# A change to a kernel

A Trainium2 kernel in raw Bass. Each change is traced through the code before it is run; then its result is given, and at the end why.

## The inputs

From the reference program:

~~~python
D_MODEL = 1024
BATCH = 1
SEQ = 256
DEPTH = 2
HEAD_DIM = 128
MOBA_HEADS = 4
RET_HEADS = 4
MOBA_BLOCK = 256
MOBA_TOPK = 3
MOBA_QCHUNK = 32
RET_CHUNK = 128
CONV_WIDTH = 3
PEER_HEADS = 8
PEER_NKEYS = 128
PEER_NEXPERTS = PEER_NKEYS * PEER_NKEYS
PEER_TOPK = 16
PEER_DKEY = 256
PEER_TOKCHUNK = 128
ROPE_THETA = 10000.0
EPS = 1e-6
N_EVEN = (DEPTH + 1) // 2
N_ODD = DEPTH // 2
MOBA_W = MOBA_HEADS * HEAD_DIM
RET_W = RET_HEADS * HEAD_DIM
EVEN_SPLITS = (MOBA_W, MOBA_W, MOBA_W, RET_W, RET_W, RET_W, RET_W)
EVEN_IN = sum(EVEN_SPLITS)
EVEN_OUT_IN = MOBA_W + RET_W
DEPTH_2 = 1
N_META = 16
BLOCK = 128
PAD_FRONT = BLOCK - N_META
HEAD_DIM_2 = 64
FOX_HEADS = 8
SWA_Q_HEADS = 8
SWA_KV_HEADS = 2
WINDOW = 128
N_BUCKETS = 32
MAX_DISTANCE = 128
D_FF = 2816
NEG = -1e30
FORGET_BIAS_INIT = 2.0
FOX_W = FOX_HEADS * HEAD_DIM_2
SWA_QW = SWA_Q_HEADS * HEAD_DIM_2
SWA_KVW = SWA_KV_HEADS * HEAD_DIM_2
D_IN = 3 * FOX_W + FOX_HEADS + SWA_QW + 2 * SWA_KVW + 2 * D_MODEL
def setup_inputs(seed=0):
    out = dict(first_inputs(seed))
    for name, value in second_inputs(seed + 1).items():
        if name != "x":
            out[name + "_2"] = value
    return out
def setup_inputs(seed=0):
    import zlib
    import numpy as np
    out = dict(_drawn_inputs(seed))
    spreads = {}
    factors = {'norm_ffn': 4.555,
     'forget_bias_2': 38.912,
     'fox_q_norm_2': 3.734,
     'fox_k_norm_2': 4.102,
     'swa_q_norm_2': 5.887,
     'swa_k_norm_2': 5.759,
     'swa_sinks_2': 8.0}
    for name, (base, spread) in spreads.items():
        noise = np.random.default_rng([zlib.crc32(name.encode()), seed]).standard_normal(out[name].shape)
        drawn = base * np.exp(spread * noise) if base else spread * noise
        out[name] = __import__('jax').numpy.asarray(drawn.astype(out[name].dtype))
    for name, factor in factors.items():
        out[name] = (out[name] * factor).astype(out[name].dtype)
    return out
~~~

## The kernel

This version passes the check below. Parts that the changes do not touch are left out, as marked.

~~~python
from contextlib import ExitStack
import numpy as np
import concourse.bass as bass
from concourse import mybir
ALU = mybir.AluOpType
ACT = mybir.ActivationFunctionType
AX = mybir.AxisListType
F32 = mybir.dt.float32
F32R = mybir.dt.float32r
F16 = mybir.dt.float16
U32 = mybir.dt.uint32
P = 128
D = 1024
K = D // P
S = 256
META = 16
TA = META + S
# ... lines 18 to 22 left out
HEADS = 4
RING = 4
AHEAD = 2
HELD = 40
HALF = 64
NKEYS = 128
PH = 8
TOPK = 16
GATE_SCALE = 2.0 ** 15
CANDS = 4 * TOPK + 4 * (TOPK - 4)
CHUNKS = NKEYS
# ... lines 34 to 88 left out
             ("proj", 12), ("mean", 10), ("proj", 13), ("mean", 11), ("swaval", 0), ("mean", 12), ("mean", 13)]
MIX_IN = [j for kind, j0 in MIX_ITEMS for j in {"proj": [j0], "val": [QK2 + 2 * j0, QK2 + 2 * j0 + 1], "swaval": [QK2 + 4]}.get(kind, [])]
ATT_ITEMS = attention_items(2 * FOXH * NT)
# ... lines 92 to 100 stand in the diff
for _j in range(16):
    QUERY_ITEMS.append(("query", _j))
    if _j == 5:
        QUERY_ITEMS.append(("rstd", 0))
# ... lines 105 to 111 stand in the diff
    if _l == 1:
        STAGES += [("odd", len(ODD_ITEMS)), ("oddout", K)]
    STAGES += [(f"norm{2 * _l + 1}", 1), (f"query{_l}", len(QUERY_ITEMS))]
    for _x, (_kind, _e, _h, _steps) in enumerate(SEGMENTS):
        if _x == 1:
            STAGES += [(f"turn{_l}", 2)]
        STAGES += [(f"expert{_l}.{_x}", _steps * ITEMS_OF[_kind])]
# ... lines 119 to 127 left out
def plan_slots():
    slots, base = [], {}
    def linear(name, items, kinds, array, first=0):
        base[name] = len(slots)
        n = first
        for i, (kind, j) in enumerate(items):
            if kind in kinds:
                last = items.index(("lastval", j)) if ("lastval", j) in items and kind == "val" else i
# ... lines 136 to 140 left out
        base[name] = len(slots)
# ... lines 142 to 155 left out
        for x, (kind, e, h, steps) in enumerate(SEGMENTS):
# ... lines 157 to 189 left out
ARENA = (HELD + HALF) * S
# ... lines 191 to 193 left out
        self.sem, self.n = sem, 0
    def up(self):
        self.n += 1
        return 1
def build(nc, a):
    with ExitStack() as ctx:
        def sb(name, shape, dt=F32):
            return ctx.enter_context(nc.sbuf_tensor(name, shape, dt))
        def sem(name):
            return ctx.enter_context(nc.semaphore(name))
        stream = sb("stream", [P, K, TA])
        normed_parts = [sb(f"normed_{x}", [P, K * TA + P - META], F32R) for x in ("hi", "lo")]
        normed_hi, normed_lo = [x[:, 0:K * TA].rearrange("p (k t) -> p k t", k=K) for x in normed_parts]
        ring = sb("ring", [P, RING, D])
        ring_hi = sb("ring_hi", [P, RING, D], F32R)
        ring_lo = sb("ring_lo", [P, RING, D], F32R)
        const = sb("const", [P, N_CONST])
        rstd = sb("rstd", [P, TA])
        lead_gain = sb("lead_gain", [P, 2, K])
        desk = sb("desk", [P, 3 * 2 * (P + 4 * HALF)])
        normed = desk[:, 0:K * TA].rearrange("p (k t) -> p k t", k=K)
        product = sb("product", [P, 2, S])
        sub_keys = desk[:, 0:16 * NKEYS].rearrange("p (h e) -> p h e", e=NKEYS)
# ... lines 217 to 224 stand in the diff
        square_sum = gate_b.rearrange("p k t -> p (k t)")[:, 0:TA]
        square = gate_b.rearrange("p k t -> p (k t)")[:, TA:3 * TA].rearrange("p (b t) -> p b t", b=2)
        by_token = desk[:, 0:NT * D].rearrange("p (t d) -> p t d", t=NT)
        spare = gate_b.rearrange("p k t -> p (k t)")[:, 3 * TA:3 * TA + S]
        gate2 = [desk[:, 0:K * S].rearrange("p (k t) -> p k t", k=K), gate_b]
        picks = sb("picks", [P, 4, S], F16)
        gate_rest = rstd[:, 0:S]
        keys4 = sb("keys4", [P, NKEYS, 4], F16)
        small = sb("small", [P, 16])
        ranks = sb("ranks", [P, TOPK, 4], F16)
        with nc.sbuf_tensor("arena", [P, ARENA], F32) as arena:
            pass
        arena_parts = sb("arena_parts", [P, ARENA], F32R)
        acc = ctx.enter_context(nc.psum_tensor("acc", [P, 4, 512], F32))
        work = ctx.enter_context(nc.psum_tensor("work", [P, 4, 512], F32))
        def cst(name, rows=P):
# ... lines 241 to 248 left out
        def view(group, shape, arena=arena):
            n = int(np.prod(shape))
            at = used.get(group, 0)
# ... lines 252 to 286 left out
        best_f = view("peer", [NT * 16 * TOPK // 2]).bitcast(F16).rearrange("p (t x r h) -> p t x r h", t=NT, x=2, r=TOPK)
        cand = view("peer", [PH, TOPK * TOPK])
        cand2 = view("peer", [PH, TOPK * TOPK])
        rank_hot = cand.rearrange("p h n -> p (h n)")[:, 0:PH * TOPK * TOPK // 2].bitcast(F16).rearrange("p (r n) -> p r n", r=TOPK)
        rank_key = cand.rearrange("p h n -> p (h n)")[:, PH * TOPK * TOPK // 2:].bitcast(F16).rearrange("p (r n) -> p r n", r=TOPK)
        pair = view("peer", [NT, PH * TOPK])
        pair_at = view("peer", [PH * TOPK])
        pair_ab = cand2.rearrange("p h n -> p (h n)")[:, 0:4 * PH * TOPK].rearrange("p (x k) -> p x k", x=4)
        pair_f = view("peer", [4 * PH * TOPK // 2]).bitcast(F16).rearrange("p (x n) -> p x n", x=4)
        chosen = view("peer", [NT, 3, PH * TOPK])
# ... lines 297 to 303 stand in the diff
        ff_gate = view("ffn", [2, TA])
        used["lead"] = 16384
        squares = view("lead", [K, TA])
        squares4 = view("lead", [K, S])
        raw7_hi, raw7_lo = [view("lead", [K, S], arena_parts) for _ in range(2)]
# ... lines 309 to 312 left out
        scores2 = arena[:, scores2_at:scores2_at + 4 * (TA + 4)].rearrange("p (b t) -> p b t", b=4)
# ... lines 314 to 338 left out
        bank_done = [sem(f"bank_done{b}") for b in range(4)]
        bank_free = [sem(f"bank_free{b}") for b in range(4)]
        chunk_ready, chunk_used = sem("chunk_ready"), sem("chunk_used")
        hi_ready, lo_ready = sem("hi_ready"), sem("lo_ready")
# ... lines 343 to 348 stand in the diff
        first_hi, first_lo, first_square = sem("first_hi"), sem("first_lo"), sem("first_square")
        first_sum, first_done, first_root, first_rstd = sem("first_sum"), sem("first_done"), sem("first_root"), sem("first_rstd")
# ... lines 351 to 353 left out
        retroot_ready, retinv_ready = sem("retroot_ready"), sem("retinv_ready")
        atthi_ready, rethi_ready = sem("atthi_ready"), sem("rethi_ready")
# ... lines 356 to 362 stand in the diff
        table_ready, table_stored, bias_in = sem("table_ready"), sem("table_stored"), sem("bias_in")
        branch_ready = sem("branch_ready")
# ... lines 365 to 375 left out
        def done(w):
            return bank_done[w % 4], w // 4 + 1
        def freed(w):
            return bank_free[w % 4], w // 4 + 1
# ... lines 380 to 395 left out
        def split_hi(act, n, i=0, slots=4, step=1):
            if n >= RING:
                act.wait_ge(*used_by_pe(n - RING, i, step))
            act.wait_ge(landed[n % RING], i * (16 * slots // RING) + 16 * (n // RING + 1))
            width = SLOTS[n][2]
            act.activation(ring_hi[:, n % RING, 0:width], ring[:, n % RING, 0:width], ACT.Copy).then_inc(hi_ready, 1)
        def split_lo(eng, n, i=0, slots=4):
            eng.wait_ge(hi_ready, i * slots + (n + 1))
# ... lines 404 to 419 left out
        def _(sp):
# ... lines 421 to 425 left out
            def expert_loads(l):
                for x, (kind, e, h, steps) in enumerate(SEGMENTS):
                    base, per = SLOT0[f"expert{l}.{x}"], 4 * SLOTS_OF[kind]
                    for q in range(per):
                        load(base + q)
                    with sp.Fori(0, steps // 4 - 1) as i:
                        for q in range(per, 2 * per):
                            n = base + q
                            array, index, _, _ = SLOTS[n]
                            sp.wait_ge(lo_ready, i * per + (n - RING + 1))
# ... lines 436 to 461 left out
        def _(pool):
# ... lines 463 to 465 left out
            for x, slots in enumerate(POOL_SLOTS):
                if x % 3 == 0:
# ... lines 468 to 470 left out
                        pool.wait_ge(lead_lo, K)
                    pool.dma_start(desk[:, 0:16 * NKEYS], a[f"subkey{x // 3}"]).then_inc(keys_in, 16)
# ... lines 473 to 478 stand in the diff
            for b in range(2):
                pool.memset(prob2[:, b, 1, 0, :], 0.0).then_inc(memset_done, 1)
# ... lines 481 to 488 left out
            pool.dma_start(a["scratch"].rearrange("q h d -> h q d"),
                           table_out[0:FOXH, :].unsqueeze(1).to_broadcast([FOXH, P, DTAB])).then_inc(table_stored, 16)
# ... lines 491 to 497 left out
        def _(pe):
            def norm(n, cols):
# ... lines 500 to 503 left out
                pe.matmul(work[:, w % 4, 0:width], cst("inv_d"), square_sum[:, 0:width], start=True, stop=True).then_inc(bank_done[w % 4], 1)
            def project(w, n, cols, hi=normed_hi, lo=normed_lo, ready=None):
# ... lines 506 to 512 left out
                mm.then_inc(bank_done[w % 4], 1)
            def project_two(w, n, cols, ready, count, hi=normed_hi, lo=normed_lo, then=lambda k: None):
# ... lines 515 to 518 left out
                for k in range(K):
                    pe.wait_ge(ready, count + k + 1)
                    for x in range(2):
                        mm = product3(pe, work[:, (w + x) % 4, 0:width], n + x, k, hi[:, k, cols], lo[:, k, cols], k == 0, k == K - 1)
                        if k == K - 1:
                            mm.then_inc(bank_done[(w + x) % 4], 1)
# ... lines 525 to 527 left out
            def values(w, n, slots, tiles):
                wait_bank(pe, w)
                pe.wait_ge(lo_ready, n + slots)
# ... lines 531 to 540 left out
                mm.then_inc(bank_done[w % 4], 1)
            def even():
                n = SLOT0["even"]
                for kind, j in EVEN_ITEMS:
# ... lines 545 to 585 left out
                    elif kind == "inner":
# ... lines 587 to 590 left out
                        pe.matmul(bank[:, S:S + P], k[:, P:S], q[:, P:S], start=True, stop=True).then_inc(bank_done[w % 4], 1)
                    elif kind == "outer":
# ... lines 593 to 598 left out
                        pe.matmul(bank[:, P:S], inner1[:, j % 2, S:S + P], v[:, 1, :], start=False, stop=True).then_inc(bank_done[w % 4], 1)
                    elif kind == "back":
# ... lines 601 to 604 left out
                        mm.then_inc(bank_done[w % 4], 1)
            def even_out():
                n, w0 = SLOT0["evenout"], W0["evenout"]
                soon = [k for k in range(K) if k not in LATE_BLOCKS]
                order = [(c, k) for ks in (soon, LATE_BLOCKS) for c in range(2) for k in ks] + [(c, k) for c in range(2, K) for k in range(K)]
                for c, k in order:
# ... lines 611 to 617 left out
                    if k == K - 1:
                        mm.then_inc(bank_done[w % 4], 1)
            def linear(name, hi, lo, width, ready, blocks=K, first=range(K)):
                n = SLOT0[name]
                for c in range(K):
# ... lines 623 to 632 left out
                    mm.then_inc(bank_done[w % 4], 1)
                    n += -(-blocks // K)
            def peer(l):
                n = SLOT0[f"query{l}"]
                for i, (kind, j) in enumerate(QUERY_ITEMS):
# ... lines 638 to 644 left out
                    elif kind == "rstd":
# ... lines 646 to 649 left out
                        mm.then_inc(bank_done[w % 4], 1)
                    else:
# ... lines 652 to 654 left out
                        for y in range(2):
                            hp = 2 * g + y
# ... lines 657 to 669 stand in the diff
                    pe.wait_ge(lo_ready, i * slots + (n + 1))
                    m = n % RING
                    for t in range(NT):
                        by_hi, by_lo = [weighed[:, x, e % 4, t * P:(t + 1) * P] for x in range(2)]
                        for x, (tokens, rows) in enumerate(((by_hi, ring_hi), (by_hi, ring_lo), (by_lo, ring_hi))):
                            for half in range(2):
# ... lines 676 to 692 stand in the diff
                    def turn_picks():
                        for t in range(NT):
# ... lines 695 to 699 left out
                            mm.then_inc(bank_done[w % 4], 1)
                    def four(at, i):
                        for j in range(at, at + 4):
                            n = base + j * SLOTS_OF[kind]
# ... lines 704 to 711 stand in the diff
                            if e is not None:
                                down(n, e + j, i, per)
                    head = 4 if e == 0 else 0
                    tail = 4 if x == 0 or e is not None and e + steps == CHUNKS else 0
                    if head:
                        four(0, 0)
                    if steps - head - tail:
                        with pe.Fori(0, (steps - head - tail) // 4) as i:
# ... lines 720 to 727 stand in the diff
                    for t in range(NT):
                        mm = pe.transpose(acc[:, c // 2, (c % 2) * S + t * P:(c % 2) * S + (t + 1) * P], by_token[:, t, c * P:(c + 1) * P], ident)
# ... lines 730 to 763 left out
            def mix():
                w0, n = W0["mix"], SLOT0["mix"]
                for i, (kind, j) in enumerate(MIX_ITEMS):
# ... lines 767 to 769 left out
                    if kind == "forget":
# ... lines 771 to 773 left out
                        mm.then_inc(bank_done[w % 4], 1)
# ... lines 775 to 784 left out
                    elif kind == "mean":
                        wait_bank(pe, w)
                        pe.wait_ge(qksq_ready, j + 1)
                        pe.matmul(work[:, w % 4, 0:width], cst("inv_half"), qk2sq[:, j % BEHIND, 0:width], start=True, stop=True).then_inc(bank_done[w % 4], 1)
# ... lines 789 to 807 left out
            def half_gate(x, u):
                g, first = x * K + u // 2, u % 2 == 0
# ... lines 810 to 829 left out
            def attend():
                w0, n_before = W0["att"], HEADS * NT
                pe.wait_ge(qk2_ready, 8)
                pe.wait_ge(forget_lo, 1)
                for i, (kind, u) in enumerate(ATT_ITEMS):
# ... lines 835 to 858 left out
                    else:
# ... lines 860 to 868 left out
                        for b in range(NT + 1):
                            rows, t = min(P, TA - b * P), max(b - 1, 0)
# ... lines 871 to 891 left out
        def _(act):
# ... lines 893 to 941 left out
            def even():
                n = SLOT0["even"]
                for kind, j in EVEN_ITEMS:
# ... lines 945 to 986 left out
                    elif kind == "scale":
# ... lines 988 to 991 left out
                        ins.then_inc(bank_free[b % 4], 1)
                    elif kind == "out":
                        b = even_bank("mix", j)
                        act.wait_ge(*done(b))
                        act.activation(att1_hi[:, j, :], work[:, b % 4, 0:S], ACT.Copy).then_inc(atthi_ready, 1)
                    elif kind == "hi":
                        act.wait_ge(*freed(even_bank("back", j)))
                        act.activation(att1_hi[:, HEADS + j, :], ret1t[:, j, :], ACT.Copy).then_inc(rethi_ready, 1)
# ... lines 1000 to 1016 left out
            def peer(l):
# ... lines 1018 to 1028 left out
                if l:
                    act.wait_ge(meta_scaled, 1)
                    act.activation(normed_hi[:, :, 0:META], product[:, 0, 0:K * META].rearrange("p (k t) -> p k t", k=K), ACT.Copy).then_inc(meta_scaled, 1)
                n += 2
                for i, (kind, j) in enumerate(QUERY_ITEMS):
# ... lines 1034 to 1042 left out
                    else:
                        empty(w, sub[:, j[1], j[0], :, :], work[:, w % 4, 0:2 * NKEYS].rearrange("p (x e) -> p x e", x=2))
                def gate_exp(t):
                    act.wait_ge(*freed(W0[f"query{l}"] + QUERY_ITEMS.index(("rstd", 0))))
                    act.wait_ge(gate_diff_ready, NT * l + t + 1)
                    act.activation(chosen[:, t, 2, :].rearrange("p (k h) -> p h k", h=PH), pair[:, t, :].rearrange("p (h k) -> p h k", k=TOPK), ACT.Exp, scale=small[:, 2 + t:3 + t]).then_inc(gate_exp_ready, 1)
                def gelu(w, h, i=0, step=1):
                    act.wait_ge(bank_done[w % 4], i * step + (w // 4 + 1))
                    if h >= HELD:
                        act.wait_ge(chunk_ready, i * 4 + (l * CHUNKS + h - HELD + 1))
                    else:
# ... lines 1054 to 1062 stand in the diff
                            w = W0[f"turn{l}"] + t
                            act.wait_ge(*done(w))
# ... lines 1065 to 1072 stand in the diff
                                store_picks()
                            for y in range(slots):
# ... lines 1075 to 1086 stand in the diff
                        for at in (8, 12, 16):
                            four(at, 0)
                        gate_exp(1)
                        four(20, 0)
                    else:
                        with act.Fori(0, steps // 4 - 1) as i:
                            four(4, i)
                ahead[0] = SLOT0[f"expert{l}.{len(SEGMENTS) - 1}"] + SEGMENTS[-1][3] + AHEAD
                act.wait_ge(chunk_used, (l + 1) * CHUNKS)
                for half in range(2):
                    act.activation(by_token[:, 0, half * 512:(half + 1) * 512], acc[:, 2 * half, :], ACT.Copy).then_inc(first_turned, 1)
                lead_norm(l)
            def lead_norm(l):
# ... lines 1100 to 1103 left out
                for k in range(K):
                    gain = gains[:, 2, k:k + 1] if l == 0 else gain45[:, k:k + 1]
                    act.wait_ge(stream_block, l * K + k + 1)
                    act.activation(normed_hi[:, k, XS], stream[:, k, XS], ACT.Copy, scale=gain).then_inc(lead_hi, 1)
                    act.activation(squares[:, k, XS], stream[:, k, XS], ACT.Square, scale=1.0 if l == 0 else root4[:, k:k + 1]).then_inc(lead_square, 1)
# ... lines 1109 to 1146 left out
            def mix():
                w0, n = W0["mix"], SLOT0["mix"]
# ... lines 1149 to 1193 left out
            def finish_gates(b, x):
                pair = gate2[x][:, 2 * b:2 * b + 2, :]
# ... lines 1196 to 1201 left out
            def attend():
                w0 = W0["att"]
                def beside(u):
                    if u < UNITS:
                        split_to(SLOT0["gates"] + u // 2)
                    if u < 20 and u % 4 == 0 and u:
                        hold_gates(u // 4 - 1)
# ... lines 1209 to 1238 left out
        def _(dve):
# ... lines 1240 to 1251 left out
            def norm(n, cols, beside=lambda k: None):
# ... lines 1253 to 1262 left out
                first = K * NORMS.index(n)
# ... lines 1264 to 1366 left out
            def soft_rows(items, name, scores, n_before, term, width_of, sink, out, beside=lambda u: None):
                w0 = W0[name]
# ... lines 1369 to 1449 left out
            def choose(l):
# ... lines 1451 to 1462 left out
                for t in range(NT):
# ... lines 1464 to 1470 left out
                    shape = [P, PH, TOPK, TOPK]
# ... lines 1472 to 1475 left out
                    at = pair_at.rearrange("p (h k) -> p h k", k=TOPK)
                    top16(lambda r: top[:, r, :], lambda r: u32(at[:, r, :]), lambda r: cand[:, r, 0:CANDS], lambda r: cand2[:, r, 0:CANDS], PH).then_inc(vec.sem, vec.up())
# ... lines 1478 to 1480 left out
                    dve.tensor_tensor(top, top, psum8[:, t, 1, :].unsqueeze(2).to_broadcast([P, PH, TOPK]), ALU.subtract).then_inc(gate_diff_ready, 1)
# ... lines 1482 to 1490 left out
                    for x in range(2):
                        dve.scalar_tensor_tensor(pair_ab[:, 2 + x, :], pair_f[:, 2, :], float(TOPK), pair_ab[:, x, :], ALU.is_ge, ALU.mult).then_inc(vec.sem, vec.up())
# ... lines 1493 to 1495 left out
                    for x in range(2):
                        shape = [P, TOPK, PH * TOPK // 4, 4]
                        dve.tensor_tensor(rank_hot.rearrange("p r (n f) -> p r n f", f=4), pair_f[:, x, :].rearrange("p (n f) -> p n f", f=4).unsqueeze(1).to_broadcast(shape),
                                          ranks[:, :, :].unsqueeze(2).to_broadcast(shape), ALU.is_equal).then_inc(vec.sem, vec.up())
                        step()
                        weights(next(left))
                        shape = [P, TOPK, TOPK, PH]
                        dve.tensor_tensor(rank_key.rearrange("p r (k h) -> p r k h", h=PH), rank_hot.rearrange("p r (k h) -> p r k h", h=PH),
                                          best_f[:, t, x, :, :].unsqueeze(2).to_broadcast(shape), ALU.mult).then_inc(vec.sem, vec.up())
# ... lines 1505 to 1519 left out
                    dve.tensor_tensor(gate, gate, psum8[:, t, 0, :].unsqueeze(2).to_broadcast([P, PH, TOPK]), ALU.mult).then_inc(picks_ready, 1)
            def peer(l):
# ... lines 1522 to 1524 left out
                if l:
                    dve.wait_ge(meta_in, 16)
                    scaled = product[:, 0, 0:K * META].rearrange("p (k t) -> p k t", k=K)
                    dve.tensor_tensor(scaled, stream[:, :, 0:META], gains[:, 5, :].unsqueeze(2).to_broadcast([P, K, META]), ALU.mult).then_inc(meta_scaled, 1)
# ... lines 1529 to 1533 left out
                    dve.wait_ge(*freed(W0[f"turn{l}"] + t))
                dve.tensor_copy(picks[:, 2, :], gate_rest).then_inc(vec.sem, vec.up())
                step()
# ... lines 1537 to 1584 stand in the diff
                        for b in range(4):
                            dve.wait_ge(*freed(last - b))
                    def four(at, i):
                        for j in range(at, at + 4):
                            if e is not None:
# ... lines 1590 to 1608 stand in the diff
                    dve.tensor_copy(by_token[:, 1, half * 512:(half + 1) * 512], acc[:, 2 * half + 1, :]).then_inc(second_turned, 1)
                lead_norm(l)
            def lead_norm(l):
                n, width = (SLOT0["odd"], S) if l == 0 else (SLOT0["ffn1"], TA)
                for k in range(K + 1):
# ... lines 1614 to 1616 left out
                    if k:
                        gain = gains[:, 2, k - 1:k] if l == 0 else gain45[:, k - 1:k]
                        dve.wait_ge(lead_hi, l * K + k)
                        dve.scalar_tensor_tensor(normed_lo[:, k - 1, XS], stream[:, k - 1, XS], gain, normed_hi[:, k - 1, XS].bitcast(F32), ALU.mult, ALU.subtract
# ... lines 1621 to 1628 left out
                if l == 0:
                    dve.tensor_tensor(spare, rstd[:, 0:S], rstd[:, 0:S], ALU.mult).then_inc(vec.sem, vec.up())
                    step()
            def odd():
# ... lines 1633 to 1635 left out
                for i, (kind, c) in enumerate(ODD_ITEMS):
# ... lines 1637 to 1639 left out
                    if kind == "value":
                        dve.wait_ge(*freed(w - 1))
                        dve.tensor_tensor(cg[:, b, :], cg[:, b, :], spare, ALU.mult).then_inc(vec.sem, vec.up())
                        step()
                        dve.wait_ge(*done(w))
                        if c >= 2:
                            dve.wait_ge(zy_ready, c - 1)
                        dve.tensor_tensor(u_pad[:, b, 2:S + 2], work[:, w % 4, 0:S], cg[:, b, :], ALU.mult).then_inc(bank_free[w % 4], 1)
                        step()
                        dve.wait_ge(*freed(w))
                        dve.tensor_scalar(y_tmp[:, b, 0, :], u_pad[:, b, 0:S], conv[:, 0, c:c + 1], None, ALU.mult).then_inc(vec.sem, vec.up())
                        step()
                        dve.scalar_tensor_tensor(y_tmp[:, b, 1, :], u_pad[:, b, 1:S + 1], conv[:, 1, c:c + 1], y_tmp[:, b, 0, :], ALU.mult, ALU.add).then_inc(vec.sem, vec.up())
                        step()
                        dve.scalar_tensor_tensor(y_tmp[:, b, 0, :], u_pad[:, b, 2:S + 2], conv[:, 2, c:c + 1], y_tmp[:, b, 1, :], ALU.mult, ALU.add).then_inc(vec.sem, vec.up())
                        step()
                        dve.tensor_tensor(y_tmp[:, b, 0, :], y_tmp[:, b, 0, :], rstd[:, 0:S], ALU.mult).then_inc(vec.sem, vec.up())
                        step()
                    elif kind == "bgate":
                        dve.wait_ge(*done(w))
                        dve.tensor_tensor(y_tmp[:, b, 1, :], work[:, w % 4, 0:S], y_tmp[:, b, 0, :], ALU.mult).then_inc(bank_free[w % 4], 1)
                        dve.wait_ge(*freed(w))
                        parts(c, slice(0, S), y_tmp[:, b, 1, :], zy_ready, z2_hi, z2_lo)
            def feed_forward(x, cols):
                width = cols.stop - cols.start
                for i, (kind, c) in enumerate(FFN_ITEMS):
                    split_to(SLOT0[f"ffn{x}"] + i)
                    w = W0[f"ffn{x}"] + i
                    if kind == "ffgate":
                        dve.wait_ge(*done(w))
                        dve.tensor_tensor(ff_gate[:, c % 2, 0:width], work[:, w % 4, 0:width], rstd[:, 0:width], ALU.mult).then_inc(bank_free[w % 4], 1)
# ... lines 1671 to 1700 left out
            def mix():
                w0, n = W0["mix"], SLOT0["mix"]
# ... lines 1703 to 1820 left out
def kernel(**inputs):
# ... lines 1822 to 1868 left out
    aps, maps = {}, {}
    for name, v in arrays.items():
# ... lines 1871 to 1876 stand in the diff
    r = run_bass_kernel_spmd(nc, [maps], core_ids=[0])
    return r.results[0]["out"].transpose(1, 0, 2).reshape(D, S).T[None]
~~~

## The check

Each version is built for the chip and then run in the instruction-level simulator with its race detector on. The run must end, and the outputs must be finite and agree with the reference within bounds. A version can fail by a data race, a semaphore race, a deadlock, NaN or inf, wrong values, a read of memory that it has not written, or a refusal by the build. The simulator fills memory that was never written with NaN and refuses most reads of bytes that still belong to an earlier tile.

## Change 1, to the kernel above

~~~diff
--- before.py
+++ after.py
@@ -92,9 +92,10 @@
 UNITS = 2 * FOXH * NT
 GATES = 2 * K
 BRANCH_ITEMS = [(kind, c) for c in range(K) for kind in ("foxout", "swaout")]
-SEGMENTS = [("up", None, 0, 24), ("upcoef", None, 24, 16), ("pair", 0, 40, 40), ("pair", 40, 80, 8),
-            ("down", 48, None, 16), ("upcoef", None, 88, 16), ("pair", 64, 104, 16), ("pair", 80, 120, 8),
-            ("down", 88, None, 32), ("down", 120, None, 8)]
+SEGMENTS = [("up", None, 0, 24), ("upcoef", None, 24, 16), ("pair", 0, 40, 40), ("pair", 40, 80, 24),
+            ("pair", 64, 104, 16), ("pair", 80, 120, 8), ("down", 88, None, 32), ("down", 120, None, 8)]
+BLOCK = 4
+STEP_TOKENS = 4 * BLOCK
 SUMMED = [1, 3, 6, 7]
 NORMS = [1, 3, 6, 7]
 QUERY_ITEMS = []
@@ -105,7 +106,7 @@
     if _j and _j % 2 == 0:
         QUERY_ITEMS += [("score", (t, _j // 2 - 1)) for t in range(NT)]
 QUERY_ITEMS += [("score", (t, PH - 1)) for t in range(NT)]
-ITEMS_OF = {"up": 1, "upcoef": 3, "pair": 1, "down": 0}
+ITEMS_OF = {"up": 1, "upcoef": 5, "pair": 1, "down": 0}
 SLOTS_OF = {"up": 1, "upcoef": 1, "pair": 2, "down": 1}
 STAGES = [("even", len(EVEN_BANKS)), ("evenout", K)]
 for _l in range(2):
@@ -217,8 +218,8 @@
         rows = desk[:, :].bitcast(F16).rearrange("p (b e t) -> p b e t", b=3, t=4)
         last = product[:, :, :].rearrange("p b t -> p (b t)").bitcast(F16).rearrange("p (e t) -> p e t", t=4)
         hot_second = [rows[:, b, 0:P, :] for b in range(3)] + [rstd[:, 0:2 * P].bitcast(F16).rearrange("p (e t) -> p e t", t=4)]
-        hot_first = [rows[:, b, P:P + HALF, :] for b in range(3)] + [last[:, 0:HALF, :]]
-        hot_gated = [x.rearrange("p (x e) t -> p x e t", x=2) for x in [rows[:, b, P + HALF:P + 3 * HALF, :] for b in range(3)] + [last[:, HALF:3 * HALF, :]]]
+        hot_first = sb("hot_first", [P, 2, NKEYS, BLOCK], F16)
+        hot_gated = [x.rearrange("p (x e) t -> p x e t", x=2) for x in [rows[:, b, P:3 * P, :] for b in range(3)] + [last]]
         with nc.sbuf_tensor("gate_b", [P, K, S], F32) as gate_b:
             pass
         weighed = sb("weighed", [P, 2, 4, S], F32R)
@@ -297,7 +298,8 @@
         psum8 = view("peer", [NT, 2, PH])
         raw_hi, raw_lo = [arena_parts[:, (HELD - 2 * K + x * K) * S:(HELD - K + x * K) * S].rearrange("p (k t) -> p k t", k=K) for x in range(2)]
         hidden = arena[:, 0:HELD * S].rearrange("p (h t) -> p h t", t=S)
-        coef = arena[:, HELD * S:].rearrange("p (t e) -> p t e", e=HALF)
+        coef = arena[:, HELD * S:].rearrange("p (g t f) -> p g t f", t=S, f=BLOCK)
+        coef_later = gate_b.rearrange("p k t -> p (k t)").rearrange("p (b g t f) -> p b g t f", b=2, t=STEP_TOKENS, f=BLOCK)
         ff_hi, ff_lo = [view("ffn", [FC, TA], arena_parts) for _ in range(2)]
         ff_hid = view("ffn", [2, TA])
         ff_silu = view("ffn", [2, TA])
@@ -343,6 +345,7 @@
         squares_ready, plain_ready, lead_ready = sem("squares_ready"), sem("plain_ready"), sem("lead_ready")
         square_used, raw_lead, raw_ready = sem("square_used"), sem("raw_lead"), sem("raw_ready")
         coef_read, hots_used = sem("coef_read"), sem("hots_used")
+        spilled, coef_in = [sem("spilled0"), sem("spilled1")], sem("coef_in")
         stream_block = sem("stream_block")
         normed_ready, stream_ready = sem("normed_ready"), sem("stream_ready")
         turned_ready = sem("turned_ready")
@@ -356,7 +359,7 @@
         mixed_ready = sem("mixed_ready")
         zy_ready = sem("zy_ready")
         gate_diff_ready, gate_exp_ready, picks_ready = sem("gate_diff_ready"), sem("gate_exp_ready"), sem("picks_ready")
-        hots_ready, hots_read = sem("hots_ready"), sem("hots_read")
+        hots_ready = sem("hots_ready")
         ff_ready = sem("ff_ready")
         qksq_ready, qkstd_ready, qk2_ready = sem("qksq_ready"), sem("qkstd_ready"), sem("qk2_ready")
         forget_in, forget_out, forget_ready = sem("forget_in"), sem("forget_out"), sem("forget_ready")
@@ -473,6 +476,14 @@
                 pool.wait_ge(lo_ready, slots[0])
                 for n in slots:
                     split_lo(pool, n)
+                if x % 3 == 2:
+                    l = x // 3
+                    for b in range(2):
+                        pool.wait_ge(spilled[b], 16 * 8 * (l + 1))
+                    for g in range(HALF // BLOCK):
+                        pool.wait_ge(chunk_ready, l * CHUNKS + BLOCK * (g + 1))
+                        pool.dma_start(coef[:, g, :, :].rearrange("p t f -> p (t f)"), a["coef_later"][l, g]).then_inc(coef_in, 16)
+                        pool.wait_ge(coef_in, 16 * (l * (HALF // BLOCK) + g + 1))
             pool.wait_ge(stream_ready, 5)
             pool.memset(table[:, :], NEG).then_inc(memset_done, 1)
             pool.memset(forget[:, :, :], 0.0).then_inc(memset_done, 1)
@@ -657,13 +668,12 @@
                             pe.wait_ge(*freed(W0[f"query{l}"] + QUERY_ITEMS.index(("query", hp))))
                             mm = pe.matmul(work[:, w % 4, y * P:(y + 1) * P], query[:, hp, t * P:(t + 1) * P], sub_keys[:, hp, :], start=True, stop=True)
                         mm.then_inc(bank_done[w % 4], 1)
-                def up(n, w, i=0, slots=4, step=1, coef_item=None):
+                def up(n, w, i=0, slots=4, step=1, beside=lambda k: None):
                     pe.wait_ge(bank_free[w % 4], i * step + w // 4)
                     pe.wait_ge(lo_ready, i * slots + (n + 1))
                     for k in range(K):
                         mm = product3(pe, work[:, w % 4, 0:S], n, k, normed_hi[:, k, XS], normed_lo[:, k, XS], k == 0, k == K - 1)
-                        if coef_item is not None and k == K // 2 - 1:
-                            coefficients(*coef_item, i)
+                        beside(k)
                     mm.then_inc(bank_done[w % 4], 1)
                 def down(n, e, i=0, slots=4):
                     pe.wait_ge(chunk_ready, i * 4 + (l * CHUNKS + e + 1))
@@ -676,17 +686,14 @@
                                 mm = pe.matmul(acc[:, 2 * half + t, :], tokens, rows[:, m, half * 512:(half + 1) * 512],
                                                start=(e == 0 and x == 0), stop=(e == CHUNKS - 1 and x == 2), skip_group_check=True)
                     mm.then_inc(chunk_used, 1)
-                def coefficients(w, count, i=0, step=3):
+                def coefficients(w, count, i=0, step=5):
                     pe.wait_ge(bank_free[w % 4], i * step + w // 4)
-                    for b in range(2):
-                        pe.wait_ge(hots_ready, i * 16 + (2 * count + b + 1))
-                        for t in range(4):
-                            y = 4 * b + t
-                            for x in range(2):
-                                at = (2 * count + b) % 4
-                                mm = pe.matmul(work[:, w % 4, y * HALF:(y + 1) * HALF], hot_second[at][:, :, t], hot_gated[at][:, x, :, t], start=(x == 0), stop=(x == 1))
-                        mm.then_inc(*((hots_read, 1) if b == 0 else (bank_done[w % 4], 1)))
-                built = l * 2 * S // 8
+                    pe.wait_ge(hots_ready, i * 16 + (count + 1))
+                    for t in range(BLOCK):
+                        for x in range(2):
+                            mm = pe.matmul(work[:, w % 4, t * P:(t + 1) * P], hot_second[count % 4][:, :, t], hot_gated[count % 4][:, x, :, t], start=(x == 0), stop=(x == 1))
+                    mm.then_inc(bank_done[w % 4], 1)
+                built = l * S // BLOCK
                 pe.wait_ge(normed_ready, K * (l + 1))
                 for x, (kind, e, h, steps) in enumerate(SEGMENTS):
                     w0, base, per, step = W0[f"expert{l}.{x}"], SLOT0[f"expert{l}.{x}"], 4 * SLOTS_OF[kind], ITEMS_OF[kind]
@@ -704,8 +711,10 @@
                             if x == 0 and j == steps - 1:
                                 turn_picks()
                             if kind == "upcoef":
-                                up(n, w0 + step * j, i, per, step, (w0 + step * j + 1, built + 2 * j))
-                                coefficients(w0 + step * j + 2, built + 2 * j + 1, i)
+                                w, count = w0 + step * j + 1, built + 4 * j
+                                up(n, w - 1, i, per, step, lambda k: k in (2, 5) and coefficients(w + k // 3, count + k // 3, i))
+                                coefficients(w + 2, count + 2, i)
+                                coefficients(w + 3, count + 3, i)
                             elif h is not None:
                                 up(n, w0 + step * j, i, per, step)
                                 n += 1
@@ -720,8 +729,6 @@
                             four(head, i)
                     if tail:
                         four(steps - tail, 0)
-                    if kind == "upcoef":
-                        built += S // 8
                 for c in range(K):
                     pe.wait_ge(first_turned, 2 * l + c // 4 + 1)
                     pe.wait_ge(second_turned, 2 * l + c // 4 + 1)
@@ -1054,9 +1061,18 @@
                         act.wait_ge(stream_ready, 2 * l + 1)
                     act.activation(hidden[:, bass.ds(i * 4 + h % HELD, 1), :].squeeze(1) if not isinstance(i, int) else hidden[:, h % HELD, :],
                                    work[:, w % 4, 0:S], ACT.Gelu).then_inc(bank_free[w % 4], 1)
-                def store_coef(w, at, i=0, step=3):
-                    act.wait_ge(bank_done[w % 4], i * step + (w // 4 + 1))
-                    act.activation(arena[:, bass.ds(i * (64 * HALF) + (HELD * S + at * HALF), 8 * HALF)], work[:, w % 4, :], ACT.Copy, scale=1.0 / GATE_SCALE).then_inc(bank_free[w % 4], 1)
+                def store_coef(w, j, b):
+                    act.wait_ge(*done(w))
+                    groups = work[:, w % 4, :].rearrange("p (t g f) -> p t g f", t=BLOCK, f=BLOCK)
+                    n = HALF // BLOCK
+                    act.activation(coef_later[:, j % 2, :, b * BLOCK:(b + 1) * BLOCK, :].rearrange("p g t f -> p t g f"), groups[:, :, n:2 * n, :], ACT.Copy, scale=1.0 / GATE_SCALE)
+                    at = j * STEP_TOKENS + b * BLOCK
+                    act.activation(coef[:, :, at:at + BLOCK, :].rearrange("p g t f -> p t g f"), groups[:, :, 0:n, :], ACT.Copy, scale=1.0 / GATE_SCALE).then_inc(bank_free[w % 4], 1)
+                def spill(w, j):
+                    act.wait_ge(*freed(w))
+                    at = j * STEP_TOKENS * BLOCK
+                    act.dma_start(a["coef_later"][l, :, :, at:at + STEP_TOKENS * BLOCK].rearrange("g p x -> p g x"),
+                                  coef_later[:, j % 2, :, :, :].rearrange("p g t f -> p g (t f)")).then_inc(spilled[j % 2], 16)
                 for x, (kind, e, h, steps) in enumerate(SEGMENTS):
                     def store_picks():
                         for t in range(NT):
@@ -1065,8 +1081,6 @@
                             act.activation(gate_rest[:, t * P:(t + 1) * P], work[:, w % 4, 2 * P:3 * P], ACT.Copy, scale=GATE_SCALE)
                             act.activation(picks[:, 0:2, t * P:(t + 1) * P], work[:, w % 4, 0:2 * P].rearrange("p (x q) -> p x q", x=2), ACT.Copy).then_inc(bank_free[w % 4], 1)
                     w0, base, slots, step = W0[f"expert{l}.{x}"], SLOT0[f"expert{l}.{x}"], SLOTS_OF[kind], ITEMS_OF[kind]
-                    if kind == "upcoef" and x > 1:
-                        act.wait_ge(chunk_ready, l * CHUNKS + HALF)
                     def four(at, i):
                         for j in range(at, at + 4):
                             if x == 0 and j == steps - 1:
@@ -1075,12 +1089,21 @@
                                 n = base + j * slots + AHEAD + y
                                 split_hi(act, n, i, 4 * slots, step)
                             if kind == "upcoef":
-                                store_coef(w0 + step * j + 1, 16 * j, i)
+                                if l or j >= 2:
+                                    act.wait_ge(spilled[j % 2], 16 * (8 * l + j // 2))
+                                store_coef(w0 + step * j + 1, j, 0)
+                                store_coef(w0 + step * j + 2, j, 1)
                             if h is not None:
                                 gelu(w0 + step * j, h + j, i, step)
                             if kind == "upcoef":
-                                store_coef(w0 + step * j + 2, 16 * j + 8, i)
+                                store_coef(w0 + step * j + 3, j, 2)
+                                store_coef(w0 + step * j + 4, j, 3)
+                                spill(w0 + step * j + 4, j)
                     four(0, 0)
+                    if kind == "upcoef":
+                        for at in range(4, steps, 4):
+                            four(at, 0)
+                        continue
                     if x == 0:
                         four(4, 0)
                         gate_exp(0)
@@ -1537,48 +1560,46 @@
                 dve.tensor_tensor(picks[:, 3, :], gate_rest, picks[:, 2, :], ALU.subtract).then_inc(vec.sem, vec.up())
                 step()
                 c0 = l * CHUNKS
-                def one_hots(count, tok, h0, w, i, pace=3):
-                    for b in range(2):
-                        if w is not None:
-                            if b == 0:
-                                dve.wait_ge(hots_read, i * 8 + (count - 1))
-                            else:
-                                dve.wait_ge(bank_done[w % 4], i * pace + (w // 4 + 1))
-                        of = lambda x, n: picks[:, x:x + n, bass.ds(i * 64 + (tok + 4 * b), 4)]
-                        at = (2 * count + b) % 4
-                        first, second = hot_first[at], hot_second[at]
-                        dve.tensor_tensor(first, keys4[:, h0:h0 + HALF, :], of(0, 1).to_broadcast([P, HALF, 4]), ALU.is_equal).then_inc(hots_used, 1)
-                        dve.tensor_tensor(second, keys4[:, :, :], of(1, 1).to_broadcast([P, P, 4]), ALU.is_equal)
-                        dve.wait_ge(hots_used, i * 16 + (2 * count + b + 1))
-                        shape = [P, 2, HALF, 4]
-                        dve.tensor_tensor(hot_gated[at], first.unsqueeze(1).to_broadcast(shape), of(2, 2).unsqueeze(2).to_broadcast(shape), ALU.mult).then_inc(hots_ready, 1)
+                def one_hots(count, tok, w, i, pace=5):
+                    if w is not None:
+                        dve.wait_ge(bank_done[w % 4], i * pace + (w // 4 + 1))
+                    of = lambda x, n: picks[:, x:x + n, bass.ds(i * 64 + tok, BLOCK)]
+                    at, first = count % 4, hot_first[:, count % 2, :, :]
+                    if count >= 2:
+                        dve.wait_ge(hots_ready, i * 16 + (count - 1))
+                    dve.tensor_tensor(first, keys4[:, :, :], of(0, 1).to_broadcast([P, P, BLOCK]), ALU.is_equal).then_inc(hots_used, 1)
+                    dve.tensor_tensor(hot_second[at], keys4[:, :, :], of(1, 1).to_broadcast([P, P, BLOCK]), ALU.is_equal)
+                    dve.wait_ge(hots_used, i * 16 + (count + 1))
+                    shape = [P, 2, P, BLOCK]
+                    dve.tensor_tensor(hot_gated[at], first.unsqueeze(1).to_broadcast(shape), of(2, 2).unsqueeze(2).to_broadcast(shape), ALU.mult).then_inc(hots_ready, 1)
                 def weigh(e, i):
                     if l or e >= 4:
                         dve.wait_ge(chunk_used, i * 4 + (c0 + e - 3))
+                    group = e % HALF // BLOCK
+                    if e >= HALF and e % BLOCK == 0:
+                        dve.wait_ge(coef_in, i * 16 + 16 * (l * (HALF // BLOCK) + group + 1))
                     if isinstance(i, int):
-                        hid, co = hidden[:, e % HELD, :], coef[:, :, e % HALF]
+                        hid, co = hidden[:, e % HELD, :], coef[:, group, :, e % BLOCK]
                     else:
-                        hid, co = hidden[:, bass.ds(i * 4 + e % HELD, 1), :].squeeze(1), coef[:, :, bass.ds(i * 4 + e % HALF, 1)].squeeze(2)
+                        hid, co = hidden[:, bass.ds(i * 4 + e % HELD, 1), :].squeeze(1), coef[:, bass.ds(i + group, 1), :, e % BLOCK].squeeze(1)
                     at = 2 * (c0 + e)
                     dve.tensor_tensor(product[:, e % 2, :], hid, co, ALU.mult).then_inc(coef_read, 1)
                     dve.wait_ge(coef_read, i * 8 + (at + 1))
                     dve.tensor_copy(weighed[:, 0, e % 4, :], product[:, e % 2, :]).then_inc(coef_read, 1)
                     dve.wait_ge(coef_read, i * 8 + (at + 2))
                     dve.tensor_tensor(weighed[:, 1, e % 4, :], product[:, e % 2, :], weighed[:, 0, e % 4, :].bitcast(F32), ALU.subtract).then_inc(chunk_ready, 1)
-                built = l * 2 * S // 8
+                built = l * S // BLOCK
                 for x, (kind, e, h, steps) in enumerate(SEGMENTS):
                     if x == 0:
                         continue
                     w0, base, slots, pace = W0[f"expert{l}.{x}"], SLOT0[f"expert{l}.{x}"], SLOTS_OF[kind], ITEMS_OF[kind]
-                    h0 = 0 if x == 1 else HALF
-                    lead = 1 if x in (1, 4, 5) else AHEAD
-                    if x in (2, 6):
+                    lead = 1 if x == 1 else AHEAD
+                    if x == 2:
                         split_lo(dve, base + 1)
-                    if x in (2, 6):
                         for b in range(4):
                             dve.wait_ge(*freed(w0 - 4 + b))
-                    elif kind == "upcoef" and (l or x > 1):
-                        dve.wait_ge(chunk_ready, c0 + h0)
+                    elif kind == "upcoef" and l:
+                        dve.wait_ge(chunk_ready, c0)
                     elif e is not None:
                         last = max(W0[f"expert{l}.{z}"] + (c - h2) * ITEMS_OF[kind2] for z, (kind2, _, h2, steps2) in enumerate(SEGMENTS)
                                    if h2 is not None for c in range(e, e + steps) if h2 <= c < h2 + steps2)
@@ -1590,19 +1611,16 @@
                                 weigh(e + j, i)
                             for y in range(slots):
                                 n = base + j * slots + lead + y
-                                if kind != "upcoef" and n >= base + lead + (x == 4):
+                                if kind != "upcoef" and n >= base + lead:
                                     split_lo(dve, n, i, 4 * slots)
                             if kind == "upcoef":
-                                for y in range(2):
-                                    if y:
+                                for b in range(4):
+                                    if b == 2:
                                         split_lo(dve, base + j + lead, i)
-                                    w = w0 + pace * (j - 1) + 1 + y if j else None
-                                    one_hots(built + 2 * j + y, 16 * j + 8 * y, h0, w, i)
+                                    one_hots(built + 4 * j + b, 16 * j + BLOCK * b, w0 + pace * (j - 1) + 1 + b if j else None, i)
                     four(0, 0)
                     with dve.Fori(0, steps // 4 - 1) as i:
                         four(4, i)
-                    if kind == "upcoef":
-                        built += S // 8
                 ahead[0] = SLOT0[f"expert{l}.{len(SEGMENTS) - 1}"] + SEGMENTS[-1][3] + AHEAD
                 dve.wait_ge(chunk_used, c0 + CHUNKS)
                 for half in range(2):
@@ -1871,6 +1889,7 @@
         v = np.ascontiguousarray(v)
         maps["in_" + name] = v
         aps[name] = nc.dram_tensor("in_" + name, list(v.shape), mybir.dt.from_np(v.dtype), kind="ExternalInput").ap()
+    aps["coef_later"] = nc.dram_tensor("coefficients_of_later_chunks", [2, HALF // BLOCK, P, S * BLOCK], F32, kind="Internal").ap()
     aps["scratch"] = nc.dram_tensor("bias_by_distance", [P, FOXH, DTAB], F32, kind="Internal").ap()
     aps["out"] = nc.dram_tensor("out", [P, K, S], F32, kind="ExternalOutput").ap()
     build(nc, aps)
~~~

### Trace

1. Hunks in order.
 - SEGMENTS: one `upcoef` segment (h 24..39) and merged pairs. `BLOCK = 4`, `STEP_TOKENS = 16`.
 - `ITEMS_OF["upcoef"]` goes from 3 to 5 bank items per step.
 - `hot_first` becomes its own buffer [P,2,128,4] F16. `hot_gated` is widened to 128 keys in `desk` and `product`.
 - `coef` is re-laid as (g t f). `coef_later` is a view of `gate_b`.
 - Semaphores `spilled0/1` and `coef_in` are new; `hots_read` goes.
 - Pool: waits on `spilled`, then reloads `coef` group by group.
 - PE: `up` takes `beside`; `coefficients` fills one bank with four tokens × 128 keys.
 - ACT: `store_coef` writes `coef` and `coef_later`, `spill` sends the latter to DRAM, and the segment is unrolled.
 - DVE: `one_hots`, `weigh` and the segment waits change.
 - A DRAM tensor `coef_later` [2,16,128,1024] is added.

2. Shapes. `desk` has 2304 words, so `rows` holds 3×384×4 halves. Keys 0:128 serve `hot_second` and 128:384 hold 2×128 for `hot_gated`. `last` is 512 words, or 256×4 halves, also 2×128. `coef` is 16×256×4 = 16384 words = HALF·S. `coef_later` is 2×16×16×4 = 2048 words = K·S. All fit.

3. Is there room for `hot_first`? It adds 2048 bytes per partition. The printed tensors give 8704 (stream) + 18304 (normed) + 49152 (rings) + 1088 + 64 + 9216 + 2048 + 2048 + 8192 + 2048 + 1024 + 64 + 128 + 106496 = 208576 bytes. That leaves about 4,200 of about 212,800 for `const` and anything unprinted. `N_CONST` is left out, so the total cannot be formed and no refusal can be shown.

4. PE banks, step j=0, first bank w0. `up` uses w0. `k in (2, 5)` gives k//3 = 0 and 1, so counts 0 and 1 go to w0+1 and w0+2; counts 2 and 3 go to w0+3 and w0+4. Bank w0+4 is the same physical bank as w0, and `pe.wait_ge(bank_free[...])` needs the gelu. ACT stores b=0 and b=1, runs gelu, then stores b=2 and b=3, so the gelu precedes and no cycle forms. Four steps take 20 items, 5 per bank, matching `i * step` with step 5. Each token's x=0/x=1 pair is adjacent, so the next `start` clears bits only after the previous sum is complete.

5. One-hots. Slot count%4 is reused at count+4. The wait names `w0 + pace * (j - 1) + 1 + b`, the bank of count-4: at j=1, b=0 that is w0+1, holding count 0. `hot_first` alternates over two; `hots_ready >= count - 1` shows the multiply of count-2 complete. Counts reach 63 in layer 0 and start at `built = 64` in layer 1. The removed `hots_read` has no remaining waiter, since each count has its own bank completion.

6. ACT stores. j=15 writes tokens 240..255, the last of 256. The source is 4×16×4, three free dimensions, and legal. The second activation carries `bank_free`, and both run in ACT's FIFO; `spill` waits on `freed(w)` of b=3 before its DMA. For j≥2 the wait `spilled[j%2] >= 16*(8*l + j//2)` covers the previous spill in that half: j=14 waits 112, after spills 0,2,..,12. Each semaphore then has only one DMA in flight. Reuse within the segment is closed.

7. Pool reload. It waits `spilled[b] >= 128*(l+1)`, eight spills per half per layer. Group 0 needs `chunk_ready >= 4`, after chunks 0..3 have been read, while chunk 64 needs `coef_in >= 16`. Chunks 4..63 need nothing from it, so the dependency is acyclic. In the Fori the index `i + group` and wait `i * 16` advance one group per four chunks. At e=68, i=0 it is group 1, wait 32. This agrees.

8. Who else owns the `gate_b` bytes that `coef_later` uses? The code reads `with nc.sbuf_tensor("gate_b", [P, K, S], F32) as gate_b: pass` and next `weighed = sb("weighed", [P, 2, 4, S], F32R)`. The first allocation is released, and the next has the same 8192 bytes, so `weighed` lies over `gate_b`. Words 0..1023 (`weighed[:,0,...]`) are `coef_later[:,0]`; words 1024..2047 (`weighed[:,1,...]`) are `coef_later[:,1]`.

9. When does DVE first write `weighed`? In segment x=2, e=0. Its waits there are `split_lo(dve, base + 1)`, which waits on `hi_ready` in its printed line, then `dve.wait_ge(*freed(w0 - 4 + b))` for four banks. Those are the releases of the last coefficient banks of j=15, all four stores. `weigh(0)` in layer 0 skips `chunk_used` and skips `coef_in` because e < 64. It waits only on its own `coef_read`, then runs `tensor_copy(weighed[:, 0, 0, :])` and the subtraction into `weighed[:, 1, 0, :]`.

10. Does any of these prove that the spills of j=14 (half 0) and j=15 (half 1) have read their source? The spill of j=15 is issued only after `freed(w0+...b=3)`, the very increment that releases DVE. Its completion shows only in `spilled[1] >= 128`. The waiters on `spilled` are ACT at j≥2, which at j=15 asks only 112, and Pool. ACT's later `split_hi` follows the DMA's issue but not its completion. Could Pool pass the order on? Its `split_lo` calls precede the `spilled` waits in the same turn, and afterwards it raises only `coef_in`, which DVE first needs at chunk 64. PE waits on no spill. Part of `split_lo` and the Pool slot lists are left out, but the order of Pool's printed loop leaves no path.

11. The overlap is real in time too. The Trainium skill's DMA page puts about 2 µs of fixed cost on a DMA and says that issue on a queue proves nothing about completion. DVE reaches `weighed[:, 1, 0, :]` after three short 256-element operations. The store of chunk 0's low part can hit words 1024..1279 while spill j=15 still reads them. Layer 1 repeats this, as `chunk_used` there speaks only of layer 0's matmuls.

12. The opposite direction, ACT's layer-1 writes to `coef_later` after PE's layer-0 reads of `weighed`, closes with `act.wait_ge(chunk_used, (l + 1) * CHUNKS)`.

13. Weighing: bank counts, one-hot reuse, reload and shapes hold; space stays unproved either way. The unordered pair is the ACT-issued spill reading `coef_later` and DVE writing `weighed` on the same bytes, met first at the start of segment 2 in layer 0. It is unordered on every schedule and comes before any output is compared. The expected failure is a data race.

Verdict before the run: it fails with a data race (chance of passing: 8 in 100).

### Result

The version failed with a data race.

~~~text
RaceCondition: Single-core race (core 0)
WRITE(weighed) without proper synchronization with prior op READ(gate_b) that updates spilled0 to 128, but this WRITE only waited on spilled0 >= 112. The prior op is SDMA packets on HWDGE queue of Activation (qActDynamicHW) engines 0,1,2,3,4,5,6,7,8,9,10,11,12,13,14,15 (#14 on engine 0).
Prior Instruction I-14790 : ACT DMACopy wait:S[bank_free3]>=50 out=[dt.float32@coefficients_of_later_chunks_set+896:[[1024, 128], [131072, 16], [1, 64]]] in=[dt.float32@gate_b_set:[[2048, 128], [64, 16], [1, 64]]] queue=qActDynamicHW mode=Copy oob_is_err=True cce_op=AluOpType.bypass single_packet=False ant_dge_precooked=True  update:S[spilled0]+=16
Current Instruction I-19311 : DVE TensorCopy wait:S[coef_read]>=1 out=[dt.float32r@weighed_set:[[2048, 128], [1, 256]]] in=[dt.float32@product_set:[[512, 128], [1, 256]]]  update:S[coef_read]++1
~~~

## Trying a fix

Step 10 found it. DRAM offset 896 is 14 × 64, so I-14790 is `spill` for j=14, which raises `spilled0` to 128; I-19311 is `weigh(0)` writing `weighed`. DVE must await both spill counts before segment 2, or `spilled1` leaves the same race.

~~~diff
--- before.py
+++ after.py
@@ -1599,4 +1599,6 @@
                         for b in range(4):
                             dve.wait_ge(*freed(w0 - 4 + b))
+                        for b in range(2):
+                            dve.wait_ge(spilled[b], 16 * 8 * (l + 1))
                     elif kind == "upcoef" and l:
                         dve.wait_ge(chunk_ready, c0)
~~~

Each layer adds eight spills of 16 to each semaphore, so 128 and 256 mean that every spill has read `coef_later` before DVE writes `weighed`. ACT issues them without needing a chunk of this layer, so no cycle forms. Layer 1's spills follow `chunk_used`, hence these waits. No space is added. The remaining risk is a fault hidden behind the race: the Pool slot lists, the reload of `coef`, or numbers not yet compared. Chance of passing: 77 in 100.

The patched version passed the check.

The run confirms that waiting for both `spilled` counts removes the race; the patched version was not run on a chip. It cures the fault. The `spilled[1]` wait was not tested alone. "DVE must await both spill counts before segment 2" is too strong: only the writes into `weighed` need them. The patch gives up overlap of the last spills with the first product; the waits could stand inside `weigh(0)`, before the copy and the subtraction.

## Why change 1 failed

For a compute engine's write, with no later DMA of the same queue waited for, a DMA's source stays in use until its completion count is full. The release of the bank that fed it shows only that the compute which filled the source is done. The rule comes from the Trainium skill's DMA page, where only the full semaphore increment shows a DMA complete, and from `weighed` lying over `gate_b`.

Before the change `store_coef` wrote straight into the arena, so no spill read these bytes.

A chip is exposed too (not run): an overwritten source would send wrong coefficients to DRAM for chunks 64 and up.

The trace in hindsight. The forecast of a data race was right. Steps 8 to 10 decided it, and step 10 named both j=14 and j=15.

One slip, in step 11: "after three short 256-element operations". The product and the copy come first and the subtraction itself writes `weighed[:, 1, 0, :]`, so two precede it.

Step 3's sum recounts to 208576 bytes and left space open because `N_CONST` is not printed; the run got past the build, which settles it. Step 10 rested partly on left-out `split_lo` lines and Pool slot lists; the message's "only waited on spilled0 >= 112" bears it out for `spilled0`, and the patched version passed with the missing waits added.

To carry over. When a change gives a DMA a source in bytes shared with another tensor, check that the next write by a compute engine under the other name is ordered, by its own wait or by one that it follows, after the full completion of every DMA that still reads those bytes, not just after the compute that filled the source.
